# A change to a kernel

A Trainium2 kernel in Tile for eight cores. Each change is traced through the code before it is run; then its result is given, and at the end why.

## The inputs

From the reference program:

~~~python
D_MODEL = 2048
BATCH = 1
SEQ = 256
DEPTH = 2
N_MIXERS = 2
N_SSM_LAYERS = (DEPTH + 1) // 2
N_ATTN_LAYERS = DEPTH // 2
SSM_EXPAND = 2
D_INNER = SSM_EXPAND * D_MODEL
SSM_HEAD_DIM = 64
SSM_HEADS = D_INNER // SSM_HEAD_DIM
SSM_GROUPS = 8
SSM_STATE = 128
CONV_WIDTH = 4
CHUNK = 128
CONV_DIM = D_INNER + 2 * SSM_GROUPS * SSM_STATE
IN_PROJ_DIM = D_INNER + CONV_DIM + SSM_HEADS
ATTN_GROUPS = ((128, 1), (512, 4), (2048, 16))
N_ATTN_GROUPS = len(ATTN_GROUPS)
HEADS_PER_GROUP = 16
ATTN_HEAD_DIM = 64
ATTN_WIDTH = HEADS_PER_GROUP * ATTN_HEAD_DIM
QKV_DIM = 3 * N_ATTN_GROUPS * ATTN_WIDTH
D_FF = 4 * D_MODEL
EPS = 1e-5
kernel_name = "hybrid_ssd_dilated_alibi_trunk"
_drawn_inputs = setup_float32
def setup_float32(seed: int = 0) -> dict:
    key = jax.random.key(0)
    ks = jax.random.split(key, 20)
    f32 = jnp.float32
    nS, nA, L = N_SSM_LAYERS, N_ATTN_LAYERS, DEPTH
    def normal(k, shape, scale):
        return jax.random.normal(k, shape, f32) * scale
    x = jax.random.normal(ks[0], (BATCH, SEQ, D_MODEL), f32)
    norm_mix = 1.0 + normal(ks[1], (L, D_MODEL), 0.02)
    norm_mlp = 1.0 + normal(ks[2], (L, D_MODEL), 0.02)
    ssm_w_in = normal(ks[3], (nS, D_MODEL, IN_PROJ_DIM), D_MODEL ** -0.5)
    ssm_conv_w = normal(ks[4], (nS, CONV_WIDTH, CONV_DIM), CONV_WIDTH ** -0.5)
    ssm_conv_b = normal(ks[5], (nS, CONV_DIM), 0.02)
    dt0 = jnp.exp(jax.random.uniform(ks[6], (nS, SSM_HEADS), f32,
                                     math.log(1e-3), math.log(1e-1)))
    ssm_dt_bias = dt0 + jnp.log(-jnp.expm1(-dt0))
    ssm_a_log = jnp.log(jax.random.uniform(ks[7], (nS, SSM_HEADS), f32, 1.0, 16.0))
    ssm_d = 1.0 + normal(ks[8], (nS, SSM_HEADS), 0.02)
    ssm_norm_w = 1.0 + normal(ks[9], (nS, D_INNER), 0.02)
    ssm_w_out = normal(ks[10], (nS, D_INNER, D_MODEL), D_INNER ** -0.5)
    attn_w_qkv = normal(ks[11], (nA, D_MODEL, QKV_DIM), D_MODEL ** -0.5)
    attn_w_o = normal(ks[12], (nA, ATTN_WIDTH, D_MODEL), ATTN_WIDTH ** -0.5)
    mlp_w1 = normal(ks[13], (L, D_MODEL, D_FF), D_MODEL ** -0.5)
    mlp_w2 = normal(ks[14], (L, D_FF, D_MODEL), D_FF ** -0.5)
    final_norm = 1.0 + normal(ks[15], (D_MODEL,), 0.02)
    return {"x": x, "norm_mix": norm_mix, "norm_mlp": norm_mlp,
            "ssm_w_in": ssm_w_in, "ssm_conv_w": ssm_conv_w, "ssm_conv_b": ssm_conv_b,
            "ssm_dt_bias": ssm_dt_bias, "ssm_a_log": ssm_a_log, "ssm_d": ssm_d,
            "ssm_norm_w": ssm_norm_w, "ssm_w_out": ssm_w_out,
            "attn_w_qkv": attn_w_qkv, "attn_w_o": attn_w_o,
            "mlp_w1": mlp_w1, "mlp_w2": mlp_w2, "final_norm": final_norm}
def setup_float32(seed=0):
    import zlib
    import numpy as np
    out = dict(_drawn_inputs(seed))
    spreads = {}
    factors = {'norm_mlp': 2.763, 'ssm_d': 5.63, 'ssm_norm_w': 3.545, 'final_norm': 2.749}
    for name, (base, spread) in spreads.items():
        noise = np.random.default_rng([zlib.crc32(name.encode()), seed]).standard_normal(out[name].shape)
        drawn = base * np.exp(spread * noise) if base else spread * noise
        out[name] = __import__('jax').numpy.asarray(drawn.astype(out[name].dtype))
    for name, factor in factors.items():
        out[name] = (out[name] * factor).astype(out[name].dtype)
    return out
def setup_inputs():
    return {k: jnp.asarray(v).astype(jnp.bfloat16) for k, v in setup_float32(0).items()}
~~~

## The kernel

This version passes the check below.

~~~python
import numpy as np
import ml_dtypes
from concourse import mybir, bass
BF = mybir.dt.bfloat16
F32 = mybir.dt.float32
I32 = mybir.dt.int32
ACT = mybir.ActivationFunctionType
ALU = mybir.AluOpType
AX = mybir.AxisListType
CORES = ("core_a", "core_b", "hbm")
EPS = 1e-5
NEG = -1e30
DEPTH = 3
def input_shard_spec():
    return {
        "ssm_w_out": (None, CORES, None),
        "attn_w_o": (None, CORES, None),
        "mlp_w1": (None, None, CORES),
        "mlp_w2": (None, CORES, None),
    }
def _consts():
    i = np.arange(128)
    ident = np.eye(128)
    uincl = (i[:, None] <= i[None, :]).astype(np.float64)
    lstrict = (i[:, None] > i[None, :]).astype(np.float64)
    mean = np.full((128, 128), 1.0 / 2048)
    sel = (i[:, None] % 16 == np.arange(16)[None, :]).astype(np.float64)
    main = np.concatenate([ident, uincl, lstrict, mean, sel], 1)
    j = np.arange(256)
    dist = 128 + i[:, None] - j[None, :]
    masks = []
    for win, dil in ((128, 1), (512, 4), (2048, 16)):
        ok = (dist >= 0) & (dist <= win) & (dist % dil == 0)
        masks.append(np.where(ok, 0.0, NEG))
    negdist = np.where(dist >= 0, -dist, 0)
    attn = np.concatenate([negdist] + masks, 1)
    expand = np.zeros((8, 512))
    for c in range(512):
        expand[c // 64, c] = 1
    n = 48
    sl = np.exp2(-8.0 * np.arange(1, n + 1) / n).reshape(3, 16)
    slopes = np.stack([np.concatenate([sl[:, 2 * c], sl[:, 2 * c + 1]]) for c in range(8)])
    b = lambda a: np.ascontiguousarray(a.astype(ml_dtypes.bfloat16))
    return b(main), b(attn), b(expand), np.ascontiguousarray(slopes.astype(np.float32))
def kernel(tc, ins, outs):
    nc = tc.nc
    PS = bass.MemoryType.PSUM
    c_main, c_attn, c_exp, c_slope = _consts()
    d_main = nc.inline_tensor(c_main, name="cmain")
    d_attn = nc.inline_tensor(c_attn, name="cattn")
    d_exp = nc.inline_tensor(c_exp, name="cexp")
    d_slope = nc.inline_tensor(c_slope, name="cslope")
    from contextlib import ExitStack
    with ExitStack() as es:
        P = es.enter_context(tc.tile_pool(name="p", bufs=1))
        W = es.enter_context(tc.tile_pool(name="w", bufs=1))
        T = es.enter_context(tc.tile_pool(name="t", bufs=2))
        ACC = es.enter_context(tc.tile_pool(name="acc", bufs=6, space=PS))
        SM = es.enter_context(tc.tile_pool(name="sm", bufs=2, space=PS))
        es.enter_context(nc.allow_low_precision("bf16 kernel"))
        ET = mybir.EngineType
        es.enter_context(tc.manual_schedule(engines={ET.PE, ET.Activation, ET.DVE, ET.SP}))
        def acc(shape, dt=F32, nm="acc"):
            return ACC.tile(shape, dt, name=nm, tag="acc")
        def sm(shape, dt=F32, nm="sm"):
            return SM.tile(shape, dt, name=nm, tag="sm")
        xf = []
        for h in range(2):
            t = W.tile([128, 2048], BF, name=f"xf{h}", tag=f"w2_3_{h}")
            xf.append(t)
        aq = nc.scalar
        rows = lambda ap: ap.rearrange("(m p) -> m p", p=128)
        vn = P.tile([128, 128], BF, name="vn")
        vec = P.tile([128, 128], BF, name="vec")
        nc.vector.memset(vn[:], 0.0)
        nc.vector.memset(vec[:], 0.0)
        epst = P.tile([128, 1], F32, name="epst")
        nc.vector.memset(epst[:], EPS)
        warm = P.tile([128, 1], F32, name="warm")
        nc.scalar.activation(warm[:], epst[:], ACT.Sqrt)
        pidg = nc.gpsimd.partition_id()
        nc.sync.dma_start(out=xf[0][:], in_=ins["x"][0, 0:128, :])
        aq.dma_start(out=vn[0:32, :], in_=ins["norm_mix"].rearrange("l (m p) -> (l m) p", p=128))
        cm = P.tile([128, 528], BF, name="cm")
        nc.sync.dma_start(out=cm[:], in_=d_main[:, :])
        ident, uincl, lstrict, meanm, sel = (cm[:, 0:128], cm[:, 128:256], cm[:, 256:384], cm[:, 384:512], cm[:, 512:528])
        aq.dma_start(out=vn[32:64, :], in_=ins["norm_mlp"].rearrange("l (m p) -> (l m) p", p=128))
        aq.dma_start(out=vn[64:80, :], in_=rows(ins["final_norm"][:]))
        expd = P.tile([8, 512], BF, name="expd")
        aq.dma_start(out=expd[:], in_=d_exp[:, :])
        nc.sync.dma_start(out=xf[1][:], in_=ins["x"][0, 128:256, :])
        pid = nc.sync.partition_id()
        hv = P.tile([128, 16], BF, name="hv")
        nc.gpsimd.dma_start(out=hv[:, 0:8], in_=ins["ssm_dt_bias"][0:1, bass.ds(pidg * 8, 8)].broadcast_to([128, 8]))
        nc.gpsimd.dma_start(out=hv[:, 8:16], in_=ins["ssm_a_log"][0:1, bass.ds(pidg * 8, 8)].broadcast_to([128, 8]))
        cw, cb_ = ins["ssm_conv_w"], ins["ssm_conv_b"]
        nc.gpsimd.dma_start(out=vec[0:16, :], in_=cw[0, :, bass.ds(pidg * 512, 512)].rearrange("t (m p) -> t m p", p=128))
        cwb = cw[0].rearrange("t (a c) -> t a c", c=1024)
        nc.gpsimd.dma_start(out=vec[16:24, :], in_=cwb[:, 4:6, bass.ds(pidg * 128, 128)])
        nc.gpsimd.dma_start(out=vec[24:28, :], in_=rows(cb_[0, bass.ds(pidg * 512, 512)]))
        nc.gpsimd.dma_start(out=vec[28:30, :], in_=cb_[0].rearrange("(a c) -> a c", c=1024)[4:6, bass.ds(pidg * 128, 128)])
        nc.gpsimd.dma_start(out=vec[30:34, :], in_=rows(ins["ssm_norm_w"][0, bass.ds(pidg * 512, 512)]))
        dsk = P.tile([8, 1], BF, name="dsk")
        nc.gpsimd.dma_start(out=dsk[:], in_=ins["ssm_d"][0, bass.ds(pidg * 8, 8)].rearrange("(p o) -> p o", o=1))
        win = ins["ssm_w_in"]
        chain = []
        gate = []
        def wload(out, in_):
            d = nc.sync.dma_start(out=out, in_=in_)
            while gate:
                tc.add_manual_dep(d.ins, gate.pop().ins.name,
                                  mybir.DependencyInfo(mybir.DependencyClass.Sync, mybir.DependencyReason.DATA), reason="after exchange")
            if len(chain) >= DEPTH:
                tc.add_manual_dep(d.ins, chain[-DEPTH].ins.name,
                                  mybir.DependencyInfo(mybir.DependencyClass.Sync, mybir.DependencyReason.DATA), reason="queue depth")
            chain.append(d)
        def wtile(tag, shape):
            return W.tile(shape, BF, name=tag, tag=tag)
        def kview(ap):
            return ap.rearrange("(k p) c -> p k c", p=128)
        wx = []
        for q in range(4):
            t = wtile(f"s{q}", [128, 4, 512])
            wload(out=t[:], in_=kview(win[0, q * 512:(q + 1) * 512, bass.ds(pid * 512 + 4096, 512)]))
            wx.append(t)
        wdt = wtile("wdt", [128, 16, 8])
        wload(out=wdt[:], in_=kview(win[0, :, bass.ds(pid * 8 + 10240, 8)]))
        wbc = []
        for b in range(2):
            t = wtile(f"bc{b}", [128, 16, 128])
            wload(out=t[:], in_=kview(win[0, :, bass.ds(pid * 128 + 8192 + b * 1024, 128)]))
            wbc.append(t)
        xo = W.tile([32, 2048], BF, name="xo", tag="w2_2_1")
        nc.sync.dma_start(out=xo[:], in_=ins["x"][0].rearrange("(h t) f -> h t f", h=2)[:, bass.ds(pid * 16, 16), :])
        wz = []
        for q in range(4):
            t = wtile(f"s{4 + q}", [128, 4, 512])
            wload(out=t[:], in_=kview(win[0, q * 512:(q + 1) * 512, bass.ds(pid * 512, 512)]))
            wz.append(t)
        wout = []
        for n in range(4):
            t = wtile(f"wo{n}", [128, 4, 512])
            wload(out=t[:], in_=kview(ins["ssm_w_out"][0, :, n * 512:(n + 1) * 512]))
            wout.append(t)
        def load_mlp(l, w1, w2):
            for fh in range(2):
                for q in range(4):
                    t = wtile(f"w1_{fh}_{q}", [128, 4, 512])
                    w1[fh][q] = t
                    wload(out=t[:], in_=kview(ins["mlp_w1"][l, q * 512:(q + 1) * 512, fh * 512:(fh + 1) * 512]))
                    yield 1
            for n in range(4):
                for q in range(2):
                    t = wtile(f"w2_{n}_{q}", [128, 4, 512])
                    w2[n][q] = t
                    wload(out=t[:], in_=kview(ins["mlp_w2"][l, q * 512:(q + 1) * 512, n * 512:(n + 1) * 512]))
                    yield 1
        rsb = [P.tile([128, 2048], BF, name=f"rsb{h}") for h in range(2)]
        agb = [P.tile([128, 8, 256], BF, name=f"agb{h}") for h in range(2)]
        shared = [t[:] for t in rsb + agb]
        cc = es.enter_context(tc.collective(replica_groups=[list(range(8))], shared_outs=shared, sems=16))
        sems = list(cc.sems)
        def do_ag(h, src):
            s = sems.pop(0)
            inc = cc.remote_dma_broadcast_einops(agb[h][:], src[:], remote_sem=s, repeat="R p f -> S p R f")
            cc.wait_inc(s, inc, acquire=[agb[h][:]])
        def do_rs(h, src):
            s = sems.pop(0)
            inc = cc.remote_dma_broadcast_einops(rsb[h][:], src[:], remote_sem=s, rearrange="R (S a) f -> S (R a) f")
            cc.wait_inc(s, inc, acquire=[rsb[h][:]])
        def rsqrt(out, ms, scale, n, tg):
            v = T.tile([128, n], F32, name="rv", tag="rv" + tg)
            nc.scalar.activation(v[:], ms, ACT.Sqrt, scale=scale, bias=epst[:])
            nc.vector.reciprocal(out, v[:])
        dgx = []
        def xin(h):
            jk = T.tile([128, 2048], BF, name="jk", tag="y4", bufs=2)
            ss = T.tile([128, 2], F32, name="ss")
            nc.scalar.activation(jk[:, 0:1024], xf[h][:, 0:1024], ACT.Square, accum_out=ss[:, 0:1])
            nc.vector.scalar_tensor_tensor(jk[:, 1024:2048], xf[h][:, 1024:2048], 1.0, xf[h][:, 1024:2048],
                                           op0=ALU.mult, op1=ALU.mult, accum_out=ss[:, 1:2])
            st = T.tile([128, 1], F32, name="st")
            nc.vector.tensor_tensor(st[:], ss[:, 0:1], ss[:, 1:2], op=ALU.add)
            r0 = T.tile([128, 1], F32, name="r0")
            rsqrt(r0[:], st[:], 1.0 / 2048, 1, f"x{h}")
            d = T.tile([128, 128], BF, name="dgx")
            nc.vector.tensor_scalar(d[:], ident, r0[:], None, op0=ALU.mult)
            dgx.append(d)
        def xtrans(h):
            for i in range(4):
                pt = acc([128, 4, 128], nm="pt")
                for k in range(4):
                    nc.tensor.matmul(pt[:, k], lhsT=xf[h][:, (i * 4 + k) * 128:(i * 4 + k + 1) * 128], rhs=dgx[h][:], start=True, stop=True)
                if i % 2 == 0:
                    nc.vector.tensor_tensor(agb[h][:].rearrange("p r (k t) -> p k r t", t=16)[:, i * 4:i * 4 + 4],
                                            pt[:].rearrange("p k (r t) -> p k r t", t=16),
                                            vt[:, i * 4:i * 4 + 4].unsqueeze(2).unsqueeze(3).broadcast_to([128, 4, 8, 16]), op=ALU.mult)
                else:
                    for k in range(4):
                        c = i * 4 + k
                        nc.scalar.activation(agb[h][:, :, c * 16:(c + 1) * 16], pt[:, k].rearrange("p (r t) -> p r t", t=16),
                                             ACT.Copy, scale=vt[:, c:c + 1])
        xin(0)
        vt = P.tile([128, 128], F32, name="vt")
        pv = sm([128, 80], F32, "pv")
        nc.tensor.matmul(pv[:], lhsT=vn[:], rhs=cm[:, 0:80], start=True, stop=True)
        nc.vector.tensor_copy(vt[:, 0:80], pv[:])
        xtrans(0)
        xin(1)
        id8 = P.tile([8, 8], F32, name="id8")
        nc.vector.tensor_copy(id8[:], cm[0:8, 0:8])
        xT = P.tile([128, 2, 16, 16], F32, name="xT")
        def xown():
            px = acc([128, 16, 32], nm="px")
            for m in range(16):
                nc.tensor.matmul(px[:, m, :], lhsT=xo[:, m * 128:(m + 1) * 128], rhs=cm[0:32, 0:32], start=True, stop=True)
            for h in range(2):
                nc.vector.tensor_copy(xT[:, h], px[:, :, h * 16:(h + 1) * 16])
        NS = [None, None]
        LAST = [None, None]
        def norm1(h, g0):
            sq = T.tile([128, 16, 16], BF, name="sq", tag=f"sq{h}", bufs=1)
            nc.scalar.activation(sq[:], xT[:, h], ACT.Square)
            gx = T.tile([128, 16, 16], F32, name="gx", tag=f"gx{h}", bufs=1)
            nc.vector.tensor_tensor(gx[:], xT[:, h], vt[:, g0:g0 + 16].unsqueeze(2).broadcast_to([128, 16, 16]), op=ALU.mult)
            NS[h] = sq, gx
        def norm2(h):
            sq, gx = NS[h]
            pst = sm([128, 16], F32, "pst")
            for m in range(16):
                nc.tensor.matmul(pst[:], lhsT=meanm, rhs=sq[:, m, :], start=m == 0, stop=m == 15)
            r = T.tile([128, 16], F32, name="r", tag=f"r{h}")
            rsqrt(r[:], pst[:], 1.0, 16, f"n{h}")
            hm = T.tile([128, 256], BF, name="hm", tag=f"hm{h}", bufs=1)
            LAST[0] = nc.vector.tensor_tensor(hm[:].rearrange("p (m t) -> p m t", m=16), gx[:], r[:].unsqueeze(1).broadcast_to([128, 16, 16]), op=ALU.mult)
            return hm
        def hk(h, k):
            return agb[h][:, :, k * 16:(k + 1) * 16]
        ngA = P.tile([128, 8], F32, name="ngA")
        dch = P.tile([128, 4], F32, name="dch")
        dgD = P.tile([128, 4, 128], BF, name="dgD")
        dgW = wtile("dgb", [128, 24, 128])
        def prep():
            pv2 = sm([128, 34], F32, "pv2")
            nc.tensor.matmul(pv2[:], lhsT=vec[:], rhs=cm[:, 0:34], start=True, stop=True)
            nc.vector.tensor_copy(vt[:, 80:114], pv2[:])
            nc.scalar.activation(ngA[:], hv[:, 8:16], ACT.Exp)
            nc.vector.tensor_scalar(ngA[:], ngA[:], -1.0, None, op0=ALU.mult)
            pd = sm([128, 4], F32, "pd")
            for m in range(4):
                nc.tensor.matmul(pd[:, m:m + 1], lhsT=expd[:, m * 128:(m + 1) * 128], rhs=dsk[:], start=True, stop=True)
            nc.vector.tensor_copy(dch[:], pd[:])
            for t in range(4):
                for m in range(6):
                    c = 80 + 4 * t + m if m < 4 else 96 + 2 * t + m - 4
                    nc.vector.tensor_scalar(dgW[:, t * 6 + m], ident, vt[:, c:c + 1], None, op0=ALU.mult)
            for m in range(4):
                nc.vector.tensor_scalar(dgD[:, m], ident, dch[:, m:m + 1], None, op0=ALU.mult)
        uT = P.tile([128, 6, 260], BF, name="uT")
        nc.vector.memset(uT[:, :, 0:4], 0.0)
        state = P.tile([128, 512], BF, name="state")
        def b3(ap, n, m):
            return ap.unsqueeze(2).broadcast_to([128, n, m])
        R = [{}, {}]
        def dt1(h):
            r = R[h]
            pdq = sm([8, 128], F32, "pdq")
            for k in range(16):
                nc.tensor.matmul(pdq[:], lhsT=wdt[:, k, :], rhs=hk(h, k), start=k == 0, stop=k == 15)
            r["dq"] = T.tile([8, 128], F32, name="dq")
            nc.vector.tensor_copy(r["dq"][:], pdq[:])
        def dt2(h):
            r = R[h]
            pdt = sm([128, 8], F32, "pdt")
            nc.tensor.matmul(pdt[:], lhsT=r["dq"][:], rhs=id8[:], start=True, stop=True)
            d0 = T.tile([128, 8], F32, name="d0")
            nc.vector.tensor_tensor(d0[:], pdt[:], hv[:, 0:8], op=ALU.add)
            dt = r["dt"] = T.tile([128, 8], F32, name="dt")
            nc.scalar.activation(dt[:], d0[:], ACT.Softplus)
            a = T.tile([128, 8], F32, name="a")
            nc.vector.tensor_tensor(a[:], dt[:], ngA[:], op=ALU.mult)
            ah = r["ah"] = T.tile([128, 8], BF, name="ah")
            nc.vector.tensor_copy(ah[:], a[:])
            al = r["al"] = T.tile([128, 8], BF, name="al")
            nc.vector.tensor_tensor(al[:], a[:], ah[:], op=ALU.subtract)
        def dt3(h):
            r = R[h]
            ah, al = r["ah"], r["al"]
            pc = sm([128, 16], F32, "pc")
            nc.tensor.matmul(pc[:, 0:8], lhsT=uincl, rhs=ah[:], start=True, stop=False, skip_group_check=True)
            nc.tensor.matmul(pc[:, 0:8], lhsT=uincl, rhs=al[:], start=False, stop=True, skip_group_check=True)
            nc.tensor.matmul(pc[:, 8:16], lhsT=lstrict, rhs=ah[:], start=False, stop=False, skip_group_check=True)
            nc.tensor.matmul(pc[:, 8:16], lhsT=lstrict, rhs=al[:], start=False, stop=True, skip_group_check=True)
            ec = r["ec"] = T.tile([128, 16], F32, name="ec")
            nc.scalar.activation(ec[:], pc[:], ACT.Exp)
            aU = r["aU"] = T.tile([128, 2, 8, 128], BF, name="aU", tag="y4", bufs=2)
            ub = uincl.unsqueeze(1).broadcast_to([128, 8, 128])
            nc.vector.tensor_tensor(aU[:, 0], ub, b3(ah[:], 8, 128), op=ALU.mult)
            nc.vector.tensor_tensor(aU[:, 1], ub, b3(al[:], 8, 128), op=ALU.mult)
        def dt4(h):
            r = R[h]
            LT = r["LT"] = T.tile([128, 8, 128], BF, name="LT", tag="b2", bufs=5)
            for g in range(2):
                pl = acc([128, 4, 128], nm="pl")
                for v in range(2):
                    nc.tensor.matmul(pl[:], lhsT=lstrict, rhs=r["aU"][:, v, g * 4:(g + 1) * 4, :], start=v == 0, stop=v == 1)
                nc.scalar.activation(LT[:, g * 4:(g + 1) * 4], pl[:], ACT.Exp)
        def s1x(h):
            o = 4 + h * 128
            pxx = acc([128, 4, 128], nm="pxx")
            for k in range(16):
                for m in range(4):
                    nc.tensor.matmul(pxx[:, m], lhsT=wx[k // 4][:, k % 4, m * 128:(m + 1) * 128], rhs=hk(h, k),
                                     start=(k == 0 and m == 0), stop=k == 15, skip_group_check=True)
                    yield 1
            nc.scalar.activation(uT[:, 0:4, o:o + 128], pxx[:], ACT.Copy)
        def s1bc(h):
            o = 4 + h * 128
            pbc = acc([128, 2, 128], nm="pbc")
            for b in range(2):
                for k in range(16):
                    nc.tensor.matmul(pbc[:, b], lhsT=wbc[b][:, k, :], rhs=hk(h, k),
                                     start=(k == 0 and b == 0), stop=k == 15, skip_group_check=True)
                    yield 1
            nc.vector.tensor_copy(uT[:, 4:6, o:o + 128], pbc[:])
        def s1z(h):
            r = R[h]
            pz = acc([128, 4, 128], nm="pz")
            for k in range(16):
                for m in range(4):
                    nc.tensor.matmul(pz[:, m], lhsT=wz[k // 4][:, k % 4, m * 128:(m + 1) * 128], rhs=hk(h, k),
                                     start=(k == 0 and m == 0), stop=k == 15, skip_group_check=True)
                    yield 1
            zs = r["zs"] = T.tile([128, 4, 128], BF, name="zs", tag="b1", bufs=6)
            nc.scalar.activation(zs[:], pz[:], ACT.Silu)
        def conv(h):
            o = 4 + h * 128
            xs = R[h]["xs"] = T.tile([128, 6, 128], BF, name="xs")
            for g, ms in enumerate(((4, 5), (0, 1, 2, 3))):
                pcv = acc([128, 4, 128], nm="pcv")
                for i, m in enumerate(ms):
                    for t in range(4):
                        nc.tensor.matmul(pcv[:, i], lhsT=dgW[:, t * 6 + m, :], rhs=uT[:, m, o - 3 + t:o + 125 + t],
                                         start=t == 0, stop=t == 3)
                for i, m in enumerate(ms):
                    nc.scalar.activation(xs[:, m], pcv[:, i], ACT.Silu, bias=vt[:, 104 + m:105 + m])
        def ssd1(h):
            r = R[h]
            xs, dt, LT = r["xs"], r["dt"], r["LT"]
            pcb = sm([128, 128], F32, "pcb")
            nc.tensor.matmul(pcb[:], lhsT=xs[:, 4], rhs=xs[:, 5], start=True, stop=True)
            cbm = T.tile([128, 128], BF, name="cbm")
            nc.vector.tensor_tensor(cbm[:], pcb[:], uincl, op=ALU.mult)
            M = r["M"] = T.tile([128, 8, 128], BF, name="M", tag="b2", bufs=5)
            nc.vector.tensor_tensor(M[:], LT[:], cbm[:].unsqueeze(1).broadcast_to([128, 8, 128]), op=ALU.mult)
            pxt = sm([128, 5, 128], BF, "pxt")
            for m in range(4):
                nc.tensor.transpose(pxt[:, m], xs[:, m], ident)
            if h == 0:
                nc.tensor.transpose(pxt[:, 4], xs[:, 4], ident)
                btk = r["btk"] = T.tile([128, 128], BF, name="btk", tag="b1", bufs=6)
                nc.scalar.copy(btk[:], pxt[:, 4])
            xdt = r["xdt"] = T.tile([128, 512], BF, name="xdt", tag="b1", bufs=6)
            nc.vector.tensor_tensor(xdt[:].rearrange("p (j d) -> p j d", j=8), pxt[:, 0:4].rearrange("p m (j d) -> p (m j) d", d=64),
                                    b3(dt[:], 8, 64), op=ALU.mult)
        def ssd2(h):
            r = R[h]
            xs, ec, M, xdt = r["xs"], r["ec"], r["M"], r["xdt"]
            py = acc([128, 512], nm="py")
            for m in range(4):
                nc.tensor.matmul(py[:, m * 128:(m + 1) * 128], lhsT=xs[:, m], rhs=dgD[:, m, :], start=m == 0, stop=False, skip_group_check=True)
            for j in range(8):
                nc.tensor.matmul(py[:, j * 64:(j + 1) * 64], lhsT=M[:, j, :], rhs=xdt[:, j * 64:(j + 1) * 64], start=False, stop=True, skip_group_check=True)
            ygb = r["ygb"] = T.tile([128, 512], BF, name="ygb", tag="b1", bufs=6)
            if h == 0:
                nc.vector.tensor_copy(ygb[:], py[:])
            else:
                po = acc([128, 512], nm="poff")
                nc.tensor.matmul(po[:], lhsT=xs[:, 5], rhs=state[:], start=True, stop=True)
                t1 = T.tile([128, 512], F32, name="t1", tag="f3", bufs=2)
                nc.vector.tensor_tensor(t1[:].rearrange("p (j d) -> p j d", j=8), po[:].rearrange("p (j d) -> p j d", j=8),
                                        b3(ec[:, 0:8], 8, 64), op=ALU.mult)
                nc.vector.tensor_tensor(ygb[:], t1[:], py[:], op=ALU.add)
        def ssd_state(h):
            r = R[h]
            xdd = T.tile([128, 512], BF, name="xdd", tag="b1", bufs=6)
            nc.vector.tensor_tensor(xdd[:].rearrange("p (j d) -> p j d", j=8), r["xdt"][:].rearrange("p (j d) -> p j d", j=8),
                                    b3(r["ec"][:, 8:16], 8, 64), op=ALU.mult)
            pst = acc([128, 512], nm="pstt")
            nc.tensor.matmul(pst[:], lhsT=r["btk"][:], rhs=xdd[:], start=True, stop=True)
            nc.scalar.copy(state[:], pst[:])
        def ssd3(h):
            r = R[h]
            pyt = sm([128, 4, 128], BF, "pyt")
            for m in range(4):
                nc.tensor.transpose(pyt[:, m], r["ygb"][:, m * 128:(m + 1) * 128], ident)
            yg = T.tile([128, 4, 128], F32, name="yg", tag="f3", bufs=2)
            nc.vector.tensor_tensor(yg[:], pyt[:], r["zs"][:], op=ALU.mult)
            ysq = r["ysq"] = T.tile([128, 4, 128], BF, name="ysq", tag="b1", bufs=6)
            nc.scalar.activation(ysq[:], yg[:], ACT.Square)
            yT = r["yT"] = T.tile([128, 4, 128], BF, name="yT", tag="b1", bufs=6)
            nc.vector.tensor_tensor(yT[:], yg[:], b3(vt[:, 110:114], 4, 128), op=ALU.mult)
        def evac(n, dst, src, scale=None):
            if n % 2:
                if scale is None:
                    i = nc.vector.tensor_copy(dst, src)
                else:
                    i = nc.vector.tensor_scalar(dst, src, scale, None, op0=ALU.mult)
            else:
                if scale is None:
                    i = nc.scalar.copy(dst, src)
                else:
                    i = nc.scalar.activation(dst, src, ACT.Copy, scale=scale)
            LAST[n % 2] = i
        def outp(h):
            r = R[h]
            pss = sm([128, 1], F32, "pss")
            for m in range(4):
                nc.tensor.matmul(pss[:], lhsT=r["ysq"][:, m], rhs=meanm[:, 0:1], start=m == 0, stop=m == 3)
            ry = T.tile([128, 1], F32, name="ry")
            rsqrt(ry[:], pss[:], 4.0, 1, f"y{h}")
            ys = T.tile([128, 2048], BF, name="ys", tag="y4", bufs=2)
            for n in range(4):
                pw = acc([128, 512], nm="pw")
                for k in range(4):
                    nc.tensor.matmul(pw[:], lhsT=r["yT"][:, k], rhs=wout[n][:, k, :], start=k == 0, stop=k == 3)
                    yield 4
                evac(n, ys[:, n * 512:(n + 1) * 512], pw[:], ry[:])
            do_rs(h, ys)
        def fold(h):
            pf = acc([128, 16, 16], nm="pf")
            for m in range(16):
                nc.tensor.matmul(pf[:, m], lhsT=rsb[h][:, m * 128:(m + 1) * 128], rhs=sel, start=True, stop=True)
            nc.vector.tensor_tensor(xT[:, h], xT[:, h], pf[:], op=ALU.add)
        def step1(h, g0):
            fold(h)
            norm1(h, g0)
        def step2(h):
            do_ag(h, norm2(h))
        def mlp1(h, w1):
            aT = R[h]["aT"] = T.tile([128, 8, 128], BF, name="aT", tag="b2", bufs=5)
            for fh in range(2):
                pa = acc([128, 4, 128], nm="pa")
                for k in range(16):
                    for f in range(4):
                        nc.tensor.matmul(pa[:, f], lhsT=w1[fh][k // 4][:, k % 4, f * 128:(f + 1) * 128], rhs=hk(h, k),
                                         start=(k == 0 and f == 0), stop=k == 15, skip_group_check=True)
                        yield 1
                rl = T.tile([128, 4, 128], F32, name="rl", tag="f3", bufs=2)
                nc.scalar.activation(rl[:], pa[:], ACT.Relu)
                nc.vector.tensor_tensor(aT[:, fh * 4:(fh + 1) * 4], rl[:], rl[:], op=ALU.mult)
        def mlp2(h, w2):
            aT = R[h]["aT"]
            ys = T.tile([128, 2048], BF, name="ys", tag="y4", bufs=2)
            pws = [acc([128, 512], nm="pw") for _ in range(2)]
            for f in range(8):
                for n in range(2):
                    nc.tensor.matmul(pws[n][:], lhsT=aT[:, f], rhs=w2[n][f // 4][:, f % 4, :], start=f == 0, stop=f == 7)
                    yield 4
            for n in range(2):
                evac(n, ys[:, n * 512:(n + 1) * 512], pws[n][:])
            for n in range(2, 4):
                pw = acc([128, 512], nm="pw")
                for f in range(8):
                    nc.tensor.matmul(pw[:], lhsT=aT[:, f], rhs=w2[n][f // 4][:, f % 4, :], start=f == 0, stop=f == 7)
                    yield 4
                evac(n, ys[:, n * 512:(n + 1) * 512], pw[:])
            do_rs(h, ys)
        kT = P.tile([128, 3, 256], BF, name="kT")
        vk = P.tile([128, 2, 3, 128], BF, name="vk")
        qp = [[P.tile([128, 3, 128], BF, name=f"qp{h}{e}") for e in range(2)] for h in range(2)]
        for h in range(2):
            nc.gpsimd.memset(qp[h][0][64:128], 0.0)
            nc.gpsimd.memset(qp[h][1][0:64], 0.0)
        w1a, w2a, w1b, w2b = ([[None] * 4 for _ in range(n)] for n in (2, 4, 2, 4))
        def prep_bias():
            for e in range(2):
                for g in range(3):
                    nc.vector.scalar_tensor_tensor(LD["bias"][:, e, g], LD["ca"][:, 0], slp[:, e * 3 + g:e * 3 + g + 1], LD["ca"][:, 1 + g], op0=ALU.mult, op1=ALU.add)
        AS = [{}, {}]
        def qkv(h):
            for t in range(2):
                pq = acc([128, 3, 128], nm="pq")
                for g in range(3):
                    for k in range(16):
                        nc.tensor.matmul(pq[:, g], lhsT=wq[t * 3 + g][:, k, :], rhs=hk(h, k), start=k == 0, stop=k == 15)
                        yield 1
                if t == 0:
                    for e in range(2):
                        sl = slice(e * 64, e * 64 + 64)
                        if e == 0:
                            nc.scalar.activation(qp[h][e][sl], pq[sl], ACT.Copy, scale=0.125)
                        else:
                            nc.vector.tensor_scalar(qp[h][e][sl], pq[sl], 0.125, None, op0=ALU.mult)
                else:
                    nc.vector.tensor_copy(kT[:, :, h * 128:(h + 1) * 128], pq[:])
            pv_ = acc([128, 3, 128], nm="pvv")
            for g in range(3):
                for k in range(16):
                    nc.tensor.matmul(pv_[:, g], lhsT=wq[6 + g][:, k, :], rhs=hk(h, k), start=k == 0, stop=k == 15)
                    yield 1
            vT = AS[h]["vT"] = T.tile([128, 3, 128], BF, name="vT", tag="b2", bufs=5)
            nc.scalar.copy(vT[:], pv_[:])
        def vtrans(h):
            pvt = sm([128, 3, 128], BF, "pvt")
            for g in range(3):
                nc.tensor.transpose(pvt[:, g], AS[h]["vT"][:, g], ident)
            nc.scalar.copy(vk[:, h], pvt[:])
        def score(h, e):
            nk = 128 * (h + 1)
            sb = T.tile([128, 3, nk], F32, name="sb", tag="f3", bufs=2)
            for g in range(3):
                psc = acc([128, nk], nm="psc")
                nc.tensor.matmul(psc[:], lhsT=qp[h][e][:, g], rhs=kT[:, g, 0:nk], start=True, stop=True)
                nc.vector.tensor_tensor(sb[:, g], psc[:], LD["bias"][:, e, g, 256 - nk:256], op=ALU.add)
            nm = T.tile([128, 1], F32, name="nm")
            nc.vector.tensor_reduce(nm[:], sb[:], axis=AX.XY, op=ALU.max, negate=True)
            pe = T.tile([128, 3, nk], BF, name="pe", tag="b2", bufs=5)
            den = T.tile([128, 1], F32, name="den")
            nc.scalar.activation(pe[:], sb[:], ACT.Exp, bias=nm[:], accum_out=den[:])
            rd = T.tile([128, 1], F32, name="rd")
            nc.vector.reciprocal(rd[:], den[:])
            AS[h][e] = pe, rd
        def ptrans(h, e):
            pe, rd = AS[h][e]
            nb = 3 * (h + 1)
            ppt = acc([128, nb, 128], BF, nm="ppt")
            pef = pe[:].rearrange("p g k -> p (g k)")
            for b in range(nb):
                nc.tensor.transpose(ppt[:, b], pef[:, b * 128:(b + 1) * 128], ident)
            pT = T.tile([128, nb, 128], BF, name="pT", tag="b2", bufs=5)
            evac(e, pT[:], ppt[:])
            AS[h][e] = pT, rd
        def pval(h):
            nb = 3 * (h + 1)
            osb = AS[h]["o"] = T.tile([128, 128], BF, name="osb")
            for e in range(2):
                pT, rd = AS[h][e]
                pov = sm([128, 64], F32, "pov")
                for b in range(nb):
                    g, kb = divmod(b, h + 1)
                    nc.tensor.matmul(pov[:], lhsT=pT[:, b], rhs=vk[:, kb, g, e * 64:(e + 1) * 64],
                                     start=b == 0, stop=b == nb - 1)
                nc.vector.tensor_scalar(osb[:, e * 64:(e + 1) * 64], pov[:], rd[:], None, op0=ALU.mult)
        def otrans(h):
            pot = sm([128, 128], BF, "pot")
            nc.tensor.transpose(pot[:], AS[h]["o"][:], ident)
            oT = AS[h]["oT"] = T.tile([128, 128], BF, name="oT")
            nc.vector.tensor_copy(oT[:], pot[:])
        def wop(h):
            ys = T.tile([128, 2048], BF, name="ys", tag="y4", bufs=2)
            for n in range(4):
                pw = acc([128, 512], nm="pw")
                nc.tensor.matmul(pw[:], lhsT=AS[h]["oT"][:], rhs=LD["wo"][:, n, :], start=True, stop=True)
                evac(n, ys[:, n * 512:(n + 1) * 512], pw[:])
            do_rs(h, ys)
        def final(h):
            hm = norm2(h)
            ft = T.tile([16, 2048], BF, name="ft", tag="y4", bufs=2)
            for g in range(4):
                pft = acc([16, 4, 128], nm="pft")
                for i in range(4):
                    m = g * 4 + i
                    nc.tensor.matmul(pft[:, i], lhsT=hm[:, m * 16:(m + 1) * 16], rhs=ident, start=True, stop=True)
                if g % 2:
                    nc.vector.tensor_copy(ft[:, g * 512:(g + 1) * 512], pft[:].rearrange("p a b -> p (a b)"))
                else:
                    nc.scalar.copy(ft[:, g * 512:(g + 1) * 512], pft[:].rearrange("p a b -> p (a b)"))
            s = sems.pop(0)
            fin = agb[h][:].rearrange("p a b -> p (a b)")
            inc = cc.remote_dma_broadcast_einops(fin, ft[:], remote_sem=s, repeat="R p f -> S (R p) f")
            cc.wait_inc(s, inc, acquire=[fin])
            nc.sync.dma_start(out=outs[0][0, h * 128:(h + 1) * 128, :], in_=fin)
        wq = []
        slp = P.tile([128, 6], F32, name="slp")
        LD = {}
        def load_attn():
            qd = ins["attn_w_qkv"]
            QT = [f"s{i}" for i in range(8)] + ["wq8"]
            for b in range(9):
                t = wtile(QT[b], [128, 16, 128])
                wq.append(t)
                for q in range(2):
                    wload(out=t[:, q * 8:(q + 1) * 8], in_=kview(qd[0, q * 1024:(q + 1) * 1024, bass.ds(pid * 128 + b * 1024, 128)]))
                    yield 1
            ca = LD["ca"] = T.tile([128, 4, 256], BF, name="ca", tag="b2", bufs=5)
            wload(out=ca[:], in_=d_attn[:, :].rearrange("p (a b) -> p a b", a=4))
            wload(out=slp[:], in_=d_slope[bass.ds(pid, 1), :].broadcast_to([128, 6]))
            LD["bias"] = W.tile([128, 2, 3, 256], F32, name="bias", tag="dgb")
            yield 1
            LD["wo"] = wtile("wo0", [128, 4, 512])
            wload(out=LD["wo"][:], in_=ins["attn_w_o"][0].rearrange("p (n c) -> p n c", n=4))
            yield 1
        def gl(g, n=None):
            gate.extend([i for i in LAST if i is not None])
            run(g, n)
        def run(g, n=None):
            c = 0
            for u in g:
                c += u
                if n is not None and c >= n:
                    return
        def chain_gens(*gs):
            for g in gs:
                yield from g
        xa, bca, za = s1x(0), s1bc(0), s1z(0)
        xb, bcb, zb = s1x(1), s1bc(1), s1z(1)
        run(xa, 32)
        xtrans(1)
        run(xb, 32)
        run(xa, 16)
        run(xb, 16)
        prep()
        run(xa)
        run(xb)
        dt1(0)
        dt1(1)
        run(bca, 16)
        dt2(0)
        dt2(1)
        run(bca)
        run(bcb, 16)
        dt3(0)
        dt3(1)
        run(bcb)
        xown()
        dt4(0)
        run(za, 16)
        dt4(1)
        conv(0)
        run(za, 24)
        ssd1(0)
        run(za)
        conv(1)
        ssd2(0)
        run(zb, 8)
        ssd_state(0)
        ssd3(0)
        run(zb, 20)
        ssd1(1)
        ma_ = load_mlp(0, w1a, w2a)
        run(ma_, 14)
        run(outp(0))
        gl(ma_)
        run(zb)
        ssd2(1)
        step1(0, 32)
        ssd3(1)
        step2(0)
        la = load_attn()
        gl(la, 2)
        run(outp(1))
        gl(la, 2)
        ma, mb = chain_gens(mlp1(0, w1a), mlp2(0, w2a)), chain_gens(mlp1(1, w1a), mlp2(1, w2a))
        run(ma, 64)
        step1(1, 32)
        run(ma, 18)
        step2(1)
        gl(la, 9)
        run(ma)
        gl(la, 2)
        lb = load_mlp(1, w1b, w2b)
        run(mb, 64)
        step1(0, 16)
        run(mb, 18)
        step2(0)
        gl(la, 4)
        run(mb)
        gl(la)
        qa, qb = qkv(0), qkv(1)
        run(qa, 64)
        step1(1, 16)
        run(qa, 18)
        step2(1)
        prep_bias()
        gl(lb)
        run(qa)
        score(0, 0)
        score(0, 1)
        run(qb, 16)
        vtrans(0)
        run(qb, 14)
        ptrans(0, 0)
        run(qb, 8)
        ptrans(0, 1)
        run(qb, 12)
        pval(0)
        run(qb, 10)
        otrans(0)
        run(qb, 8)
        wop(0)
        run(qb)
        score(1, 0)
        vtrans(1)
        score(1, 1)
        step1(0, 48)
        ptrans(1, 0)
        step2(0)
        ma, mb = chain_gens(mlp1(0, w1b), mlp2(0, w2b)), chain_gens(mlp1(1, w1b), mlp2(1, w2b))
        ptrans(1, 1)
        pval(1)
        run(ma, 8)
        otrans(1)
        run(ma, 8)
        wop(1)
        run(ma, 54)
        step1(1, 48)
        run(ma, 18)
        step2(1)
        run(ma)
        run(mb, 70)
        step1(0, 64)
        run(mb, 18)
        final(0)
        run(mb)
        step1(1, 64)
        final(1)
~~~

## The check

Each version is built for the chip and then run in the instruction-level simulator with its race detector on. The run must end, and the outputs must be finite and agree with the reference within bounds. A version can fail by a data race, a semaphore race, a deadlock, NaN or inf, wrong values, a read of memory that it has not written, or a refusal by the build. The simulator fills memory that was never written with NaN and refuses most reads of bytes that still belong to an earlier tile. Tile gives a tile its slot at its first write; tiles of one tag take their slots in the order in which the code first writes them, while other ready work may be reordered; a deadlock over slots is found when the kernel is built. The race detector takes semaphore waits and drains, with what follows from them, as order. Queue order serves between TensorE's matmuls and transposes, except in the row-tile case below; on another engine it does not order a compute instruction's write after an earlier compute instruction's read, whatever the distance. It also counts as data races, when nothing orders them, two engines on one PSUM bank and 32-partition quadrant, reads included; two matmuls from different row tiles of one tiling mode into one bank and quadrant; and two Pool instructions in which different Q7 cores both read or both write the same 16 partitions, the cores being counted from each operand's start partition. A wait on an engine's compute instruction covers its earlier compute instructions. Most reads of SBUF or PSUM bytes last written under another tensor's name are refused, padding included.

## Change 1, to the kernel above

~~~diff
--- before.py
+++ after.py
@@ -158,12 +158,17 @@
         rsb = [P.tile([128, 2048], BF, name=f"rsb{h}") for h in range(2)]
         agb = [P.tile([128, 8, 256], BF, name=f"agb{h}") for h in range(2)]
         shared = [t[:] for t in rsb + agb]
-        cc = es.enter_context(tc.collective(replica_groups=[list(range(8))], shared_outs=shared, sems=16))
+        cc = es.enter_context(tc.collective(replica_groups=[list(range(8))], shared_outs=shared, sems=20))
         sems = list(cc.sems)
         def do_ag(h, src):
             s = sems.pop(0)
             inc = cc.remote_dma_broadcast_einops(agb[h][:], src[:], remote_sem=s, repeat="R p f -> S p R f")
             cc.wait_inc(s, inc, acquire=[agb[h][:]])
+        def do_rs2(h, c, src):
+            s = sems.pop(0)
+            cs = slice(c * 1024, (c + 1) * 1024)
+            inc = cc.remote_dma_broadcast_einops(rsb[h][:, cs], src[:, cs], remote_sem=s, rearrange="R (S a) f -> S (R a) f")
+            cc.wait_inc(s, inc, acquire=[rsb[h][:, cs]])
         def do_rs(h, src):
             s = sems.pop(0)
             inc = cc.remote_dma_broadcast_einops(rsb[h][:], src[:], remote_sem=s, rearrange="R (S a) f -> S (R a) f")
@@ -172,6 +177,15 @@
             v = T.tile([128, n], F32, name="rv", tag="rv" + tg)
             nc.scalar.activation(v[:], ms, ACT.Sqrt, scale=scale, bias=epst[:])
             nc.vector.reciprocal(out, v[:])
+        def rsqrt_dve(out, ms, scale, n, tg):
+            v = T.tile([128, n], F32, name="rv", tag="rv" + tg)
+            w = T.tile([128, n], F32, name="rw", tag="rw" + tg)
+            nc.vector.tensor_scalar(v[:], ms, scale, EPS, op0=ALU.mult, op1=ALU.add)
+            nc.vector.tensor_scalar(out.bitcast(I32), v[:].bitcast(I32), -0.5, 1597463007.0, op0=ALU.mult, op1=ALU.add)
+            for _ in range(2):
+                nc.vector.scalar_tensor_tensor(w[:], out, -0.5, out, op0=ALU.mult, op1=ALU.mult)
+                nc.vector.tensor_tensor(w[:], w[:], v[:], op=ALU.mult)
+                nc.vector.scalar_tensor_tensor(out, w[:], 1.5, out, op0=ALU.add, op1=ALU.mult)
         dgx = []
         def xin(h):
             jk = T.tile([128, 2048], BF, name="jk", tag="y4", bufs=2)
@@ -418,7 +432,7 @@
             for m in range(4):
                 nc.tensor.matmul(pss[:], lhsT=r["ysq"][:, m], rhs=meanm[:, 0:1], start=m == 0, stop=m == 3)
             ry = T.tile([128, 1], F32, name="ry")
-            rsqrt(ry[:], pss[:], 4.0, 1, f"y{h}")
+            (rsqrt if h else rsqrt_dve)(ry[:], pss[:], 4.0, 1, f"y{h}")
             ys = T.tile([128, 2048], BF, name="ys", tag="y4", bufs=2)
             for n in range(4):
                 pw = acc([128, 512], nm="pw")
@@ -449,7 +463,7 @@
                 rl = T.tile([128, 4, 128], F32, name="rl", tag="f3", bufs=2)
                 nc.scalar.activation(rl[:], pa[:], ACT.Relu)
                 nc.vector.tensor_tensor(aT[:, fh * 4:(fh + 1) * 4], rl[:], rl[:], op=ALU.mult)
-        def mlp2(h, w2):
+        def mlp2(h, w2, last=False):
             aT = R[h]["aT"]
             ys = T.tile([128, 2048], BF, name="ys", tag="y4", bufs=2)
             pws = [acc([128, 512], nm="pw") for _ in range(2)]
@@ -459,13 +473,18 @@
                     yield 4
             for n in range(2):
                 evac(n, ys[:, n * 512:(n + 1) * 512], pws[n][:])
+            if last:
+                do_rs2(h, 0, ys)
             for n in range(2, 4):
                 pw = acc([128, 512], nm="pw")
                 for f in range(8):
                     nc.tensor.matmul(pw[:], lhsT=aT[:, f], rhs=w2[n][f // 4][:, f % 4, :], start=f == 0, stop=f == 7)
                     yield 4
                 evac(n, ys[:, n * 512:(n + 1) * 512], pw[:])
-            do_rs(h, ys)
+            if last:
+                do_rs2(h, 1, ys)
+            else:
+                do_rs(h, ys)
         kT = P.tile([128, 3, 256], BF, name="kT")
         vk = P.tile([128, 2, 3, 128], BF, name="vk")
         qp = [[P.tile([128, 3, 128], BF, name=f"qp{h}{e}") for e in range(2)] for h in range(2)]
@@ -509,12 +528,14 @@
         def score(h, e):
             nk = 128 * (h + 1)
             sb = T.tile([128, 3, nk], F32, name="sb", tag="f3", bufs=2)
+            mx = T.tile([128, 3], F32, name="mx")
             for g in range(3):
                 psc = acc([128, nk], nm="psc")
                 nc.tensor.matmul(psc[:], lhsT=qp[h][e][:, g], rhs=kT[:, g, 0:nk], start=True, stop=True)
-                nc.vector.tensor_tensor(sb[:, g], psc[:], LD["bias"][:, e, g, 256 - nk:256], op=ALU.add)
+                nc.vector.tensor_tensor_reduce(sb[:, g], psc[:], LD["bias"][:, e, g, 256 - nk:256], scale=1.0, scalar=3.0 * NEG,
+                                               op0=ALU.add, op1=ALU.max, accum_out=mx[:, g:g + 1])
             nm = T.tile([128, 1], F32, name="nm")
-            nc.vector.tensor_reduce(nm[:], sb[:], axis=AX.XY, op=ALU.max, negate=True)
+            nc.vector.tensor_reduce(nm[:], mx[:], axis=AX.X, op=ALU.max, negate=True)
             pe = T.tile([128, 3, nk], BF, name="pe", tag="b2", bufs=5)
             den = T.tile([128, 1], F32, name="den")
             nc.scalar.activation(pe[:], sb[:], ACT.Exp, bias=nm[:], accum_out=den[:])
@@ -554,23 +575,50 @@
                 nc.tensor.matmul(pw[:], lhsT=AS[h]["oT"][:], rhs=LD["wo"][:, n, :], start=True, stop=True)
                 evac(n, ys[:, n * 512:(n + 1) * 512], pw[:])
             do_rs(h, ys)
-        def final(h):
-            hm = norm2(h)
-            ft = T.tile([16, 2048], BF, name="ft", tag="y4", bufs=2)
-            for g in range(4):
+        FN = [{}, {}]
+        def fin_fold(h, c):
+            f = FN[h]
+            if c == 0:
+                f["sq"] = T.tile([128, 16, 16], BF, name="sq", tag=f"sq{h}", bufs=1)
+                f["gx"] = T.tile([128, 16, 16], BF, name="gxb", tag=f"hm{h}", bufs=1)
+                f["ft"] = T.tile([16, 2048], BF, name="ft", tag="y4", bufs=2)
+            ms = slice(c * 8, c * 8 + 8)
+            pf = acc([128, 8, 16], nm="pf")
+            for i in range(8):
+                m = c * 8 + i
+                nc.tensor.matmul(pf[:, i], lhsT=rsb[h][:, m * 128:(m + 1) * 128], rhs=sel, start=True, stop=True)
+            nc.vector.tensor_tensor(xT[:, h, ms], xT[:, h, ms], pf[:], op=ALU.add)
+            nc.vector.tensor_tensor(f["gx"][:, ms], xT[:, h, ms], vt[:, 64 + c * 8:72 + c * 8].unsqueeze(2).broadcast_to([128, 8, 16]), op=ALU.mult)
+            nc.scalar.activation(f["sq"][:, ms], xT[:, h, ms], ACT.Square)
+        def fin_trans(h, c):
+            f = FN[h]
+            f[c] = []
+            for g in range(2):
                 pft = acc([16, 4, 128], nm="pft")
                 for i in range(4):
-                    m = g * 4 + i
-                    nc.tensor.matmul(pft[:, i], lhsT=hm[:, m * 16:(m + 1) * 16], rhs=ident, start=True, stop=True)
-                if g % 2:
-                    nc.vector.tensor_copy(ft[:, g * 512:(g + 1) * 512], pft[:].rearrange("p a b -> p (a b)"))
-                else:
-                    nc.scalar.copy(ft[:, g * 512:(g + 1) * 512], pft[:].rearrange("p a b -> p (a b)"))
+                    m = c * 8 + g * 4 + i
+                    nc.tensor.matmul(pft[:, i], lhsT=f["gx"][:, m], rhs=ident, start=True, stop=True)
+                f[c].append(pft)
+        def fin_stat(h):
+            f = FN[h]
+            pst = sm([16, 1], F32, "pst")
+            for m in range(16):
+                nc.tensor.matmul(pst[:], lhsT=f["sq"][:, m], rhs=meanm[:, 0:1], start=m == 0, stop=m == 15)
+            v = T.tile([16, 1], F32, name="fv")
+            nc.scalar.activation(v[:], pst[:], ACT.Sqrt, bias=epst[0:16])
+            r = f["r"] = T.tile([16, 1], F32, name="fr")
+            nc.vector.reciprocal(r[:], v[:])
+        def fin_out(h, c):
+            f = FN[h]
+            for g in range(2):
+                dst = f["ft"][:, c * 1024 + g * 512:c * 1024 + (g + 1) * 512]
+                evac(g, dst, f[c][g][:].rearrange("p a b -> p (a b)"), f["r"][:])
             s = sems.pop(0)
-            fin = agb[h][:].rearrange("p a b -> p (a b)")
-            inc = cc.remote_dma_broadcast_einops(fin, ft[:], remote_sem=s, repeat="R p f -> S (R p) f")
+            cs = slice(c * 1024, (c + 1) * 1024)
+            fin = agb[h][:].rearrange("p a b -> p (a b)")[:, cs]
+            inc = cc.remote_dma_broadcast_einops(fin, f["ft"][:, cs], remote_sem=s, repeat="R p f -> S (R p) f")
             cc.wait_inc(s, inc, acquire=[fin])
-            nc.sync.dma_start(out=outs[0][0, h * 128:(h + 1) * 128, :], in_=fin)
+            nc.sync.dma_start(out=outs[0][0, h * 128:(h + 1) * 128, cs], in_=fin)
         wq = []
         slp = P.tile([128, 6], F32, name="slp")
         LD = {}
@@ -638,19 +686,19 @@
         ssd3(0)
         run(zb, 20)
         ssd1(1)
+        run(zb)
         ma_ = load_mlp(0, w1a, w2a)
-        run(ma_, 14)
+        run(ma_, 10)
         run(outp(0))
-        gl(ma_)
-        run(zb)
+        gl(ma_, 4)
         ssd2(1)
         step1(0, 32)
         ssd3(1)
         step2(0)
         la = load_attn()
-        gl(la, 2)
+        gl(ma_)
         run(outp(1))
-        gl(la, 2)
+        gl(la, 3)
         ma, mb = chain_gens(mlp1(0, w1a), mlp2(0, w2a)), chain_gens(mlp1(1, w1a), mlp2(1, w2a))
         run(ma, 64)
         step1(1, 32)
@@ -673,30 +721,34 @@
         run(qa, 18)
         step2(1)
         prep_bias()
-        gl(lb)
+        gl(lb, 8)
         run(qa)
         score(0, 0)
         score(0, 1)
         run(qb, 16)
         vtrans(0)
-        run(qb, 14)
+        run(qb, 20)
         ptrans(0, 0)
         run(qb, 8)
         ptrans(0, 1)
+        run(qb, 14)
+        pval(0)
+        run(qb, 14)
+        otrans(0)
         run(qb, 12)
-        pval(0)
-        run(qb, 10)
-        otrans(0)
-        run(qb, 8)
         wop(0)
+        gl(lb, 3)
+        run(qb, 13)
+        score(1, 0)
+        score(1, 1)
+        run(qb, 24)
+        step1(0, 48)
         run(qb)
-        score(1, 0)
-        vtrans(1)
-        score(1, 1)
-        step1(0, 48)
         ptrans(1, 0)
         step2(0)
-        ma, mb = chain_gens(mlp1(0, w1b), mlp2(0, w2b)), chain_gens(mlp1(1, w1b), mlp2(1, w2b))
+        gl(lb)
+        vtrans(1)
+        ma, mb = chain_gens(mlp1(0, w1b), mlp2(0, w2b, True)), chain_gens(mlp1(1, w1b), mlp2(1, w2b, True))
         ptrans(1, 1)
         pval(1)
         run(ma, 8)
@@ -708,10 +760,20 @@
         run(ma, 18)
         step2(1)
         run(ma)
-        run(mb, 70)
-        step1(0, 64)
-        run(mb, 18)
-        final(0)
+        run(mb, 50)
+        fin_fold(0, 0)
+        fin_fold(0, 1)
+        run(mb, 20)
+        fin_trans(0, 0)
+        fin_stat(0)
+        fin_trans(0, 1)
+        fin_out(0, 0)
+        fin_out(0, 1)
         run(mb)
-        step1(1, 64)
-        final(1)
+        fin_fold(1, 0)
+        fin_trans(1, 0)
+        fin_fold(1, 1)
+        fin_stat(1)
+        fin_trans(1, 1)
+        fin_out(1, 0)
+        fin_out(1, 1)
~~~

### Trace

1. The diff, hunk by hunk.
- `sems=20` instead of 16. `do_rs2` sends one 1024-column half of `ys` into half of `rsb[h]` on its own semaphore.
- `rsqrt_dve`: new tag `rwy0`, all DVE, int32 bitcasts. `outp(0)` uses it.
- `mlp2(..., last)`: two half sends.
- `score`: `tensor_tensor_reduce` with `mx[128,3]`, then a reduce over `mx`.
- `final` becomes `fin_fold`, `fin_trans`, `fin_stat`, `fin_out`. Tags `sq{h}`, `hm{h}`, `y4`, `fv`, `fr`; up to four `pft` in `acc`; `agb[h]` written in halves.
- Schedule: `run(zb)` earlier, `ma_` split 10/4/2, `la` 3/9/2/4/rest, `lb` 8/3/rest, `qb` counts changed, `score(1,*)` before `qb` ends, `vtrans(1)` later.

2. Semaphores. `step2` runs six times (6). `do_rs` runs in `outp` twice, first-layer `mlp2` twice, `wop` twice (6). `do_rs2` runs 2×2 (4), `fin_out` 2×2 (4). 6+6+4+4 = 20, equal to `sems=20`. Each pop gives a fresh semaphore with one wait, so no increment of one half can meet the other half's wait.

3. `rsqrt_dve`. v = 4·ms + EPS, positive. The integer step computes -0.5·bits + 1597463007 in fp32. The Trainium skill states that VectorE computes in fp32 and that integers are exact only below 2^24, so the seed is off by at most some hundred units in a word near 1e9, a relative error of about 1e-5 in the seed. Newton: w = -0.5·y·y, w·v, (w+1.5)·y. Two trips take the usual 3.4% error to about 5e-6. Operands: `pss` in PSUM is the one PSUM input; the rest are SBUF fp32 [128,1]. Tile orders the chain.

4. `score`. `psc` is PSUM, the bias slice is SBUF: one PSUM input, legal. The seed `3.0 * NEG` = -3e30 lies below any masked score near -1e30, and distance 0 is allowed in every group, so each maximum is finite. Columns g = 0, 1, 2 of `mx` are all written before `mx[:]` is read. The negated maximum over three maxima equals the old one. The builder's signature for the instruction is not printed; its operands are plain.

5. `qb` counts: can `score(1,0)` read `kT[:, :, 128:256]` before its copy? `qkv(1)` yields 48 per `t`, and the copy after the 96th yield runs only upon the next resume. The sums: 16, 36, 44, 58, 72, 84, then 13 gives 97. Yield 97 is `pv_`, g=0, k=0, so the copy `kT[:, :, h * 128:(h + 1) * 128]` has been issued, and `qp[1]` at resume 49. At 96 it would have been missing; 97 closes it. Then 24 gives 121 and the last 23 write `vT(1)`, ahead of `vtrans(1)`, which precedes `pval(1)`.

6. Tag `b2` (5 slots): `ca`, `vT0`, `pe00`, `pe01`, `pT00`, `pT01`, `pe10`, `pe11`, `vT1`, `pT10`, `pT11`. At `pT01`, `ca` (read in `prep_bias`) and `vT0` are free. At `pT10` the live ones are `pe10`, `pe11`, `vT1`, so four. At `pT11` `pe10` is read already and `vtrans(1)` has freed `vT1`. No cycle. `acc`: `score(1,*)` runs beside one open `pv_`; five slots remain.

7. Tag `b1` (6 slots) with the earlier `run(zb)`: after `xdt1`, live are `ysq0`, `yT0`, `xdt1`; `zs1` is the fourth. `ygb1` fits. `outp(0)` frees two. Nothing here waits on a later instruction of the same queue.

8. Weight loads. `ma_`: 10+4+2 = 16, all before `mlp2(0, w2a)`. `la` has 20 yields: 3+9+2+4 = 18, so `gl(la)` loads `ca`, `slp` and `wo` before `prep_bias` and `wop`. `lb`: 8+3+5 = 16 before `ma` of layer 1 starts. The gates name `LAST` instructions already issued, none of which depends on the gated load: `gl(lb, 3)` follows `wop(0)`, `gl(lb)` follows `step2(0)`.

9. Remote writes into `rsb`. `do_rs2(0, 0, ys)` lands in every core's `rsb[0]`. Might one still be folding the previous sum? The sender ran `mlp1(0)` only after every core's all-gather, and each core sends that from `norm2`, which depends on its `fold(0)`. The read precedes the write through semaphores, for both halves and both h. `evac` of n = 2, 3 writes `ys` columns 1024 on while the first half sends 0:1024; disjoint.

10. Remote writes into `agb`. `fin_out(h, 0)` scales by `f["r"]`, from `fin_stat`, which sums all 16 blocks of `sq`, hence both waits. Every core sent those halves after its `mlp1(h)` finished reading `agb[h]`. The halves go to disjoint columns, and each output DMA follows its own `cc.wait_inc`.

11. `acc` at the tail. `run(mb, 50)` and 20 more: `pa` of fh=0 is read at resume 65, `pa` of fh=1 is open. Two `pf` are freed by DVE adds issued earlier. Four `pft` plus `pa` are five of six. For h=1: two `pft`, one `pf`, two `pft`, at most five. Each `pft` is one bank; `evac(0)` reads one on ACT, `evac(1)` another on DVE, so no `pft` bank is read by two engines.

12. Shapes and values. `pst[16,1]` is `sq[:, m]` transposed times 1/2048, the mean square per token. `pft` is 16 tokens by 4 × 128 features, scaled per partition by `r`. Columns 64..79 of `vt` are `final_norm`. `gxb` is rounded to bf16 before scaling, the size of the former `hm` rounding. `ft` takes its `y4` slot at `fin_out(0,0)`, before `ys` of `mlp2(1)`; the slot before it is released by sends already issued.

13. Space. W 133376, P 33120, large T 40960, small T about 1600: 209056 bytes; four new small tags add 256, giving 209312 under about 212,800.

14. Weighing. No fault was met. The riskiest new access is `score(1,0)` on `kT` after 97 yields, closed by `run(qb, 13)` reaching one past 96; next is the half-wise write into `agb`, closed by `f["r"]`. What remains is whether the builder accepts the new VectorE forms. The forecast is a pass.

Verdict before the run: it passes the check (chance of passing: 78 in 100).

### Result

The version passed the check.

## Why change 1 passed

A near version read memory that it had not written, or went out of bounds:

~~~text
concourse.bass_interp.WorkerFailure: Worker process crashed during simulation: 1 (exit code 1), 2 (exit code 1), 4 (exit code 1), 5 (exit code 1), 6 (exit code 1), 7 (exit code 1), 8 (exit code 1)
Worker 1 raised RuntimeError: Attempt to read data for sbuf tensor kT_251 (id: 57) accessed memory that's partially uninitialized
(The other workers' errors are in this exception's `raised`, and on stderr.)
~~~

From that version to this one:

~~~diff
--- before.py
+++ after.py
@@ -739,5 +739,5 @@
         wop(0)
         gl(lb, 3)
-        run(qb, 12)
+        run(qb, 13)
         score(1, 0)
         score(1, 1)
~~~

The fragile place is `score(1, 0)`, which now stands before `qb` is exhausted. For h = 1, nk is 256, so its matmul reads `kT[:, g, 0:nk]`. Columns 128:256 are written only by `nc.vector.tensor_copy(kT[:, :, h * 128:(h + 1) * 128], pq[:])` inside `qkv(1)`, and `kT` has no memset.

Each value of `t` gives 3 × 16 = 48 yields. The copy stands after the second 48, so it is traced only when the generator is resumed for the 97th time. The counts before the last one sum to 16 + 20 + 8 + 14 + 14 + 12 = 84. `run(qb, 13)` reaches 97, and the copy precedes the score. `run(qb, 12)` stops on yield 96 with the matmuls of both values of `t` traced and the copy not.

That one count is the whole difference from the near version. Its message, "kT_251 ... partially uninitialized", fits: columns 0:128 came from `qkv(0)`, and columns 128:256 had no writer yet. A dependency is recorded from accesses in the order in which the code makes them, so a writer that comes later cannot protect the read.

The kernel before the change had a bare `run(qb)` before `score(1, 0)`. The deciding rule, that code after a yield runs at the next resume, comes from the code; the check's refusal of unwritten reads comes from the message.

On a chip. No chip run of this version is shown, and a pass in the simulator leaves that open.

The trace in hindsight. The forecast was right. Step 5 decided it: it summed the counts to 84, then 97, and noted that 96 would miss the copy, which is exactly what the near version shows. The recounts agree: 6 + 6 + 4 + 4 = 20 semaphores, 18 of 20 `la` yields before `gl(la)`, and 209312 bytes under about 212,800. The pass settles the doubt left in steps 4 and 14, whether the builder takes `tensor_tensor_reduce` and the int32 bitcast forms; step 4 rested there on a signature that is not printed.

To carry over. When a change moves a reader to before the point where a hand-stepped generator is exhausted, add up the resumes and check that they exceed the yield after which the needed write stands, since reaching that yield issues nothing that follows it.
